# A change to a kernel

A Trainium2 kernel in Tile. Each change is traced through the code before it is run; then its result is given, and at the end why.

## The reference

~~~python
import jax, jax.numpy as jnp
from jax import lax
import numpy as np
D_MODEL = 1024
BATCH = 1
SEQ = 512
DEPTH = 2
N_A = DEPTH // 2
N_B = DEPTH - N_A
N_HEADS = 16
HEAD_DIM = D_MODEL // N_HEADS
D_FF = 2816
CONV_WIDTH = 31
Q_BLOCK = 128
RMS_EPS = 1e-6
LN_EPS = 1e-5
HALF_STEP = 0.5
kernel_name = "conformer_conv_stickbreaking_yoco"
def rms_norm(x, g):
    xf = x.astype(jnp.float32)
    y = xf * lax.rsqrt(jnp.mean(xf * xf, axis=-1, keepdims=True) + RMS_EPS)
    return (y * g.astype(jnp.float32)).astype(x.dtype)
def layer_norm(x, g, b):
    xf = x.astype(jnp.float32)
    mu = jnp.mean(xf, axis=-1, keepdims=True)
    xc = xf - mu
    var = jnp.mean(xc * xc, axis=-1, keepdims=True)
    y = xc * lax.rsqrt(var + LN_EPS) * g.astype(jnp.float32) + b.astype(jnp.float32)
    return y.astype(x.dtype)
def swiglu_ffn(x, w_gate, w_up, w_down):
    return (jax.nn.silu(x @ w_gate) * (x @ w_up)) @ w_down
def conformer_conv(x, w_pw1, b_pw1, w_dw, b_dw, ln_g, ln_b, w_pw2, b_pw2):
    h = x @ w_pw1 + b_pw1
    a, gate = jnp.split(h, 2, axis=-1)
    h = a * jax.nn.sigmoid(gate)
    h = lax.conv_general_dilated(
        h, w_dw[:, None, :].astype(h.dtype),
        window_strides=(1,), padding=[(CONV_WIDTH - 1, 0)],
        dimension_numbers=('NWC', 'WIO', 'NWC'),
        feature_group_count=D_MODEL) + b_dw
    h = jax.nn.silu(layer_norm(h, ln_g, ln_b))
    return h @ w_pw2 + b_pw2
def split_heads(t):
    b, s, _ = t.shape
    return t.reshape(b, s, N_HEADS, HEAD_DIM).transpose(0, 2, 1, 3)
def stick_breaking_attention(q, k, v):
    s_len = q.shape[2]
    scale = HEAD_DIM ** -0.5
    outs = []
    for blk in range(s_len // Q_BLOCK):
        start = blk * Q_BLOCK
        end = start + Q_BLOCK
        qb = q[:, :, start:end]
        kb = k[:, :, :end]
        vb = v[:, :, :end]
        z = jnp.einsum('bhqd,bhkd->bhqk', qb, kb, preferred_element_type=jnp.float32) * scale
        t_pos = jnp.arange(start, end)[:, None]
        s_pos = jnp.arange(end)[None, :]
        causal = s_pos < t_pos
        log_beta = jax.nn.log_sigmoid(z)
        log_one_minus = jnp.where(causal, jax.nn.log_sigmoid(-z), 0.0)
        log_remain = lax.cumsum(log_one_minus, axis=3, reverse=True) - log_one_minus
        weights = jnp.where(causal, jnp.exp(log_beta + log_remain), 0.0)
        outs.append(jnp.einsum('bhqk,bhkd->bhqd', weights.astype(vb.dtype), vb))
    return jnp.concatenate(outs, axis=2)
def setup_inputs(seed: int = 0) -> dict:
    key = jax.random.key(seed)
    ks = jax.random.split(key, 32)
    f32 = jnp.float32
    def w(k, shape, fan_in):
        return jax.random.normal(k, shape, f32) * (fan_in ** -0.5)
    def gain(k, shape):
        return 1.0 + 0.02 * jax.random.normal(k, shape, f32)
    def bias(k, shape):
        return 0.01 * jax.random.normal(k, shape, f32)
    D, F = D_MODEL, D_FF
    return {
        "x": jax.random.normal(ks[0], (BATCH, SEQ, D), f32),
        "ffn1_norm": gain(ks[1], (DEPTH, D)),
        "ffn1_w_gate": w(ks[2], (DEPTH, D, F), D),
        "ffn1_w_up": w(ks[3], (DEPTH, D, F), D),
        "ffn1_w_down": w(ks[4], (DEPTH, F, D), F),
        "mix_norm": gain(ks[5], (DEPTH, D)),
        "ffn2_norm": gain(ks[6], (DEPTH, D)),
        "ffn2_w_gate": w(ks[7], (DEPTH, D, F), D),
        "ffn2_w_up": w(ks[8], (DEPTH, D, F), D),
        "ffn2_w_down": w(ks[9], (DEPTH, F, D), F),
        "conv_w_pw1": w(ks[10], (N_A, D, 2 * D), D),
        "conv_b_pw1": bias(ks[11], (N_A, 2 * D)),
        "conv_w_dw": w(ks[12], (N_A, CONV_WIDTH, D), CONV_WIDTH),
        "conv_b_dw": bias(ks[13], (N_A, D)),
        "conv_ln_g": gain(ks[14], (N_A, D)),
        "conv_ln_b": bias(ks[15], (N_A, D)),
        "conv_w_pw2": w(ks[16], (N_A, D, D), D),
        "conv_b_pw2": bias(ks[17], (N_A, D)),
        "kv_norm": gain(ks[18], (D,)),
        "w_kv": w(ks[19], (D, 2 * D), D),
        "attn_w_q": w(ks[20], (N_B, D, D), D),
        "attn_w_o": w(ks[21], (N_B, D, D), D),
        "final_norm": gain(ks[22], (D,)),
    }
def reference(x, ffn1_norm, ffn1_w_gate, ffn1_w_up, ffn1_w_down, mix_norm,
              ffn2_norm, ffn2_w_gate, ffn2_w_up, ffn2_w_down,
              conv_w_pw1, conv_b_pw1, conv_w_dw, conv_b_dw, conv_ln_g, conv_ln_b,
              conv_w_pw2, conv_b_pw2, kv_norm, w_kv, attn_w_q, attn_w_o, final_norm):
    b, s, d = x.shape
    h = x
    k_shared = None
    v_shared = None
    for layer in range(DEPTH):
        h = h + HALF_STEP * swiglu_ffn(rms_norm(h, ffn1_norm[layer]),
                                       ffn1_w_gate[layer], ffn1_w_up[layer], ffn1_w_down[layer])
        u = rms_norm(h, mix_norm[layer])
        if layer < N_A:
            i = layer
            h = h + conformer_conv(u, conv_w_pw1[i], conv_b_pw1[i], conv_w_dw[i], conv_b_dw[i],
                                   conv_ln_g[i], conv_ln_b[i], conv_w_pw2[i], conv_b_pw2[i])
        else:
            i = layer - N_A
            q = split_heads(u @ attn_w_q[i])
            o = stick_breaking_attention(q, k_shared, v_shared)
            o = o.transpose(0, 2, 1, 3).reshape(b, s, d)
            h = h + o @ attn_w_o[i]
        h = h + HALF_STEP * swiglu_ffn(rms_norm(h, ffn2_norm[layer]),
                                       ffn2_w_gate[layer], ffn2_w_up[layer], ffn2_w_down[layer])
        if layer == N_A - 1:
            kv = rms_norm(h, kv_norm) @ w_kv
            k_flat, v_flat = jnp.split(kv, 2, axis=-1)
            k_shared = split_heads(k_flat)
            v_shared = split_heads(v_flat)
    return rms_norm(h, final_norm)
_drawn_inputs = setup_inputs
def setup_inputs(seed=0):
    import zlib
    import numpy as np
    out = dict(_drawn_inputs(seed))
    spreads = {}
    factors = {'ffn1_norm': 4.834,
     'mix_norm': 4.086,
     'ffn2_norm': 5.833,
     'conv_b_pw1': 23.042,
     'conv_b_dw': 17.168,
     'conv_ln_g': 15.023,
     'conv_ln_b': 28.951,
     'conv_b_pw2': 20.68,
     'kv_norm': 17.689,
     'final_norm': 7.973}
    for name, (base, spread) in spreads.items():
        noise = np.random.default_rng([zlib.crc32(name.encode()), seed]).standard_normal(out[name].shape)
        drawn = base * np.exp(spread * noise) if base else spread * noise
        out[name] = __import__('jax').numpy.asarray(drawn.astype(out[name].dtype))
    for name, factor in factors.items():
        out[name] = (out[name] * factor).astype(out[name].dtype)
    return out
~~~

## The kernel

This version passes the check below.

~~~python
from contextlib import ExitStack
import concourse.bass as bass
from concourse import mybir
from concourse._compat import with_exitstack
F32 = mybir.dt.float32
I32 = mybir.dt.int32
BF16 = mybir.dt.bfloat16
F32R = mybir.dt.float32r
AF = mybir.ActivationFunctionType
ALU = mybir.AluOpType
PSUM = bass.MemoryType.PSUM
P = 128
D = 1024
T = 512
F = 2816
NC = D // P
NF = F // P
THIRDS = ((0, 8), (8, 16), (16, 22))
HEADS = 16
HD = 64
KW = 31
PAD = KW - 1
RMS_EPS = 1e-6
LN_EPS = 1e-5
MASKED = -1e30
SL_POOL = (1,)
WL_POOL = (1,)
UNIT = 1024
_COLS = [
    ("ffn1_0", NC), ("ffn1_1", NC), ("mix_0", NC), ("mix_1", NC), ("ffn2_0", NC), ("ffn2_1", NC),
    ("kv", NC), ("final", NC), ("b_pw1", 2 * NC), ("b_dw", NC), ("ln_g", NC), ("ln_b", NC),
    ("b_pw2", NC), ("w_dw", NC * KW),
]
OFF, NPAR = {}, 0
for _n, _c in _COLS:
    OFF[_n] = NPAR
    NPAR += _c
PE_TAPS = [8, 5, 6, 4, 10, 9, 8, 15]
POOL_TAPS = [15, 10, 11, 12, 15, 11, 7, 5]
AHEAD = 30
E_BUFS = 6
GL_BUFS = 5
GS_BUFS = 3
PR_BUFS = 3
LN_POOL = tuple(range(8))
WARM = 10
CHAINED = 0
T0 = (0, 128, 256, 256)
HALVES = ((slice(0, HD), slice(HD, P)), (slice(HD, P), slice(0, HD)))
PROJECTIONS = (
    (("v", 0), ("kq", 0)), (("kq", 1), ("kq", 2)), (("v", 1),), (("kq", 3), ("kq", 4)), (("v", 2),),
    (("kq", 5), ("kq", 6)), (("v", 3),), (("kq", 7),),
)
GROUPS = ((2, 3), (1,), (0,))
DIRECT = 6
Z_BANKS = 4
AV_BANKS = 2
PJ_BANKS = 2
SH_ACT = ()
WH_ACT = ()
@with_exitstack
def decoder_kernel(ctx, tc, xin, gu, dna, dnb, pw1, pw2, kq, wv, wo, out):
    nc = tc.nc
    V, A, G, PE = nc.vector, nc.scalar, nc.gpsimd, nc.tensor
    def pool(c, name, bufs=1, space=None):
        kw = {"space": space} if space is not None else {}
        return c.enter_context(tc.tile_pool(name=name, bufs=bufs, reuse_waits="tile", **kw))
    const = pool(ctx, "const")
    wp = pool(ctx, "wp")
    xp = pool(ctx, "xp")
    tp = pool(ctx, "tp")
    spill = ctx.enter_context(tc.tile_pool(name="spill", bufs=1, space=bass.MemoryType.DRAM))
    A.preload_act_table_set("silu_and_others")
    xpar = const.tile([P, NPAR + NC * T], F32, name="xpar")
    def col(name, c):
        o = OFF[name] + c
        if o >= NC:
            o += NC * T
        return xpar[:, o : o + 1]
    res = [xpar[:, NC + c * T : NC + (c + 1) * T] for c in range(NC)]
    def load(a, b):
        nc.sync.dma_start(xpar[:, a:b], xin[:, a:b])
    def load_x(a, b):
        load(NC + a * T if a else 0, NC + b * T)
    ones = const.tile([P, P], F32, name="ones")
    G.memset(ones, 1.0)
    onesr = const.tile([P, P], F32R, name="onesr")
    V.tensor_copy(onesr, ones)
    onesD = const.tile([P, 1], F32, name="onesD")
    G.memset(onesD, 1.0 / D)
    ident = const.tile([P, P], F32, name="ident")
    G.affine_select(
        out=ident, in_=ones, compare_op=ALU.is_equal, fill=0.0, base=0,
        pattern=[[-1, P]], channel_multiplier=1,
    )
    def split(dst_hi, dst_lo, src):
        ins = A.copy(dst_hi, src)
        V.tensor_sub(dst_lo, src, dst_hi.bitcast(F32))
        return ins
    def weight_order():
        def feed_forward(i):
            for third, (f0, f1) in enumerate(THIRDS):
                for f in range(f0, f1):
                    yield gu[i, f, 0]
                    yield gu[i, f, 1]
                for d in range(NC):
                    yield dna[i, third, d] if third < 2 else dnb[i, d]
        yield from feed_forward(0)
        for c in range(NC):
            yield pw1[c, 0]
            yield pw1[c, 1]
        for d in range(NC):
            yield pw2[d]
        yield from feed_forward(1)
        yield from feed_forward(2)
        for step in PROJECTIONS:
            for what, i in step:
                src = wv[i] if what == "v" else kq[i]
                yield src[0]
                yield src[1]
        for d in range(NC):
            yield wo[d]
        yield from feed_forward(3)
    order = weight_order()
    ready = []
    count = [0]
    def fetch(parts=1, then=None):
        src = next(order, None)
        if src is None:
            return
        n, i = src.shape[-1], count[0]
        count[0] += 1
        raw = wp.tile([P, UNIT], F32, name=f"raw{i}", tag="raw", bufs=3)
        hi = wp.tile([P, UNIT], F32R, name=f"whi{i}", tag="whi", bufs=3)
        lo = wp.tile([P, UNIT], F32R, name=f"wlo{i}", tag="wlo", bufs=3)
        step = n // parts
        for a in range(0, n, step):
            sl = slice(a, a + step)
            nc.sync.dma_start(raw[:, sl], src[:, sl])
            if a == 0 and then is not None:
                then()
            split(hi[:, sl], lo[:, sl], raw[:, sl])
        ready.append((hi, lo))
    def unit():
        w = ready.pop(0)
        fetch()
        return w
    def mm3(ps, w, x, first, last):
        PE.matmul(ps, w[0], x[0], start=first, stop=False)
        PE.matmul(ps, w[0], x[1], start=False, stop=False)
        PE.matmul(ps, w[1], x[0], start=False, stop=last)
    def at(pair, a, n):
        return pair[0][:, a : a + n], pair[1][:, a : a + n]
    def spread(ps, small, name, out_t=None, tag="ss", bufs=1, on_act=False):
        parts = tp.tile([P, 8], F32R, name=f"dp_{name}", tag="dp", bufs=1)
        V.tensor_copy(parts[:, :4], small)
        V.tensor_sub(parts[:, 4:], small, parts[:, :4].bitcast(F32))
        pb = ps.tile([P, T], F32, name=f"pb_{name}", tag=tag, bufs=bufs)
        for h in range(2):
            dg = tp.tile([P, T], F32R, name=f"dg_{name}_{h}", tag="sq", bufs=2)
            for b in range(4):
                one = parts[:, 4 * h + b : 4 * h + b + 1].bitcast(F32)
                if on_act:
                    A.activation(dg[:, b * P : (b + 1) * P], ident, AF.Copy, scale=one)
                else:
                    V.tensor_scalar_mul(dg[:, b * P : (b + 1) * P], ident, one)
            PE.matmul(pb, onesr, dg, start=h == 0, stop=h == 1)
        if out_t is None:
            return pb
        A.copy(out_t, pb)
        return out_t
    def token_sums(dst, *src):
        for b in range(4):
            for i, x in enumerate(src):
                PE.matmul(dst[:, b : b + 1], x[:, b * P : (b + 1) * P], onesD,
                          start=i == 0, stop=i == len(src) - 1)
    def inv_root(y, v, name):
        t = tp.tile([P, 4], F32, name=f"rt_{name}", tag="rt", bufs=1)
        V.tensor_scalar(y.bitcast(I32), v.bitcast(I32), 1, None, op0=ALU.logical_shift_right)
        V.tensor_scalar(
            y.bitcast(I32), y.bitcast(I32), -1, 0x5F3759DF, op0=ALU.mult, op1=ALU.add
        )
        for _ in range(3):
            V.tensor_mul(t, y, y)
            V.scalar_tensor_tensor(t, v, -0.5, t, op0=ALU.mult, op1=ALU.mult)
            V.scalar_tensor_tensor(y, t, 1.5, y, op0=ALU.add, op1=ALU.mult)
    class Norm:
        def __init__(self, name, gain, pool=None, apart=False):
            self.name, self.gain, self.pool = name, gain, pool or xp
            self.x = [None] * NC
            self.acc = tp.tile([P, T], F32, name=f"acc_{name}", tag="acc", bufs=1)
            self.n = 0
            self.parts, self.apart = [self.acc], apart
        def chunk(self, c, squares=True):
            if self.gain is not None:
                hi = self.pool.tile([P, T], F32R, name=f"xhi_{self.name}_{c}", tag="xhi", bufs=NC)
                lo = self.pool.tile([P, T], F32R, name=f"xlo_{self.name}_{c}", tag="xlo", bufs=NC)
                g = col(self.gain, c)
                A.activation(hi, res[c], AF.Copy, scale=g)
                V.scalar_tensor_tensor(
                    lo, res[c], g, hi.bitcast(F32), op0=ALU.mult, op1=ALU.subtract
                )
                self.x[c] = (hi, lo)
            if squares:
                self.square(c)
        def square(self, c):
            if self.n == 0:
                A.activation(self.acc, res[c], AF.Square)
            else:
                sq = tp.tile([P, T], F32, name=f"sq_{self.name}_{c}", tag="sq", bufs=2)
                A.activation(sq, res[c], AF.Square)
                if self.apart and self.n == NC - 1:
                    self.parts.append(sq)
                else:
                    V.tensor_add(self.acc, self.acc, sq)
            self.n += 1
        def factor(self, ps, tags=("ss", "ss"), copy=True, bufs=1):
            ss = ps.tile([P, 4], F32, name=f"ss_{self.name}", tag=tags[0], bufs=bufs)
            token_sums(ss, *self.parts)
            small = tp.tile([P, 4], F32, name=f"rs_{self.name}", tag="rs", bufs=1)
            v = tp.tile([P, 4], F32, name=f"v_{self.name}", tag="v", bufs=1)
            V.tensor_scalar_add(v, ss, RMS_EPS)
            inv_root(small, v, self.name)
            r = tp.tile([P, T], F32, name=f"r_{self.name}", tag="r", bufs=1) if copy else None
            return spread(ps, small, self.name, r, tag=tags[1], bufs=bufs)
    last = [None]
    def ffn(idx, norm, done, early=None):
        with ExitStack() as c:
            hp = pool(c, f"hid{idx}")
            ps = pool(c, f"ps{idx}", space=PSUM)
            rb = norm.factor(ps) if idx else None
            for third, (f0, f1) in enumerate(THIRDS):
                hid = []
                for f in range(f0, f1):
                    n = f"{idx}_{f}"
                    pt = []
                    for o in range(2):
                        w = unit()
                        pp = ps.tile([P, T], F32, name=f"pg{n}_{o}", tag="ps", bufs=7)
                        for k in range(NC):
                            mm3(pp, at(w, k * P, P), norm.x[k], k == 0, k == NC - 1)
                        pt.append(pp)
                    if rb is None:
                        for k in range(NC):
                            norm.square(k)
                        rb = norm.factor(ps)
                    tg = hp.tile([P, T], F32, name=f"tg{n}", tag="tg", bufs=2)
                    tu = hp.tile([P, T], F32, name=f"tu{n}", tag="tu", bufs=2)
                    V.tensor_mul(tg, pt[0], rb)
                    last[0] = A.activation(tg, tg, AF.Silu)
                    V.tensor_mul(tu, pt[1], rb)
                    V.tensor_mul(tu, tu, tg)
                    hi = hp.tile([P, T], F32R, name=f"hhi{n}", tag="hhi", bufs=8)
                    lo = hp.tile([P, T], F32R, name=f"hlo{n}", tag="hlo", bufs=8)
                    split(hi, lo, tu)
                    hid.append((hi, lo))
                    if early is not None and f == f0:
                        early(third, rb)
                for d in range(NC):
                    w = unit()
                    pd = ps.tile([P, T], F32, name=f"pd{idx}_{third}_{d}", tag="ps", bufs=7)
                    for j in range(f1 - f0):
                        mm3(pd, at(w, j * P, P), hid[j], j == 0, j == f1 - f0 - 1)
                    V.scalar_tensor_tensor(
                        res[d], pd, 0.5, res[d], op0=ALU.mult, op1=ALU.add
                    )
                    if third == 2:
                        done(d)
    if WARM:
        with ExitStack() as c:
            wm = pool(c, "wm")
            ps = pool(c, "pswm", space=PSUM)
            wz = wm.tile([P, T], BF16, name="wz")
            V.memset(wz, 0.0)
            pw = ps.tile([P, T], F32, name="pw")
            for k in range(WARM):
                PE.matmul(pw, wz[:, :P], wz, start=True, stop=True)
    n_f1 = Norm("f1_0", "ffn1_0")
    load_x(0, 1)
    fetch(parts=2, then=lambda: load_x(1, 2))
    load_x(2, 4)
    load_x(4, 6)
    load_x(6, 8)
    for c in range(NC):
        n_f1.chunk(c, squares=False)
    fetch()
    load(NC + NC * T, NPAR + NC * T)
    fetch()
    n_mix = Norm("mix_0", "mix_0")
    l0 = ctx.enter_context(ExitStack())
    x2 = pool(l0, "x2")
    conv = l0.enter_context(ExitStack())
    dg = pool(conv, "dg")
    wdl = dg.tile([P, NC * KW], F32, name="wdl")
    wdh = dg.tile([P, NC * KW], F32R, name="wdh")
    o = OFF["w_dw"]
    wdw = xpar[:, o + NC * T : o + NC * T + NC * KW]
    V.tensor_copy(wdh, wdw)
    V.tensor_sub(wdl, wdw, wdh.bitcast(F32))
    diags = {}
    def diagonal(p, ch, t, tag, bufs):
        q = ch * KW + t
        dh = p.tile([P, P], F32R, name=f"dh{q}", tag=f"{tag}h", bufs=bufs)
        dl = p.tile([P, P], F32R, name=f"dl{q}", tag=f"{tag}l", bufs=bufs)
        A.activation(dh, ident, AF.Copy, scale=wdh[:, q : q + 1].bitcast(F32))
        A.activation(dl, ident, AF.Copy, scale=wdl[:, q : q + 1])
        return dh, dl
    def early_diagonals(third, r):
        todo = [(ch, t) for ch in range(NC) for t in range(PE_TAPS[ch])][:AHEAD]
        for ch, t in todo[third::3]:
            diags[ch, t] = diagonal(dg, ch, t, "d", AHEAD)
    ffn(0, n_f1, n_mix.chunk, early=early_diagonals)
    n_f2 = Norm("f2_0", "ffn2_0", x2)
    with ExitStack() as c:
        cv = pool(c, "cv")
        ps = pool(c, "pscv", space=PSUM)
        mshift = cv.tile([P, P], F32R, name="mshift")
        V.tensor_scalar_mul(mshift, ones, -1.0 / P)
        rb = n_mix.factor(ps)
        y = []
        ws = [x2.tile([P, T], F32, name=f"ws{k}", tag="xlo", bufs=NC) for k in range(NC)]
        dsum = cv.tile([P, T], F32, name="dsum")
        dsq = cv.tile([P, T], F32, name="dsq")
        y0h = cv.tile([P, T], F32R, name="y0h")
        def gated(ch):
            pt = []
            for o in range(2):
                w = unit()
                pp = ps.tile([P, T], F32, name=f"pa{ch}_{o}", tag="ps", bufs=4)
                for k in range(NC):
                    mm3(pp, at(w, k * P, P), n_mix.x[k], k == 0, k == NC - 1)
                pt.append(pp)
            ta, tg = ws[ch % 2], ws[2 + ch % 2]
            V.tensor_mul(ta, pt[0], rb)
            V.tensor_mul(tg, pt[1], rb)
            A.activation(tg, tg, AF.Sigmoid, bias=col("b_pw1", NC + ch))
            gl = cv.tile([P, PAD + T], F32, name=f"gl{ch}", tag="gl", bufs=GL_BUFS)
            V.memset(gl[:, :PAD], 0.0)
            V.scalar_tensor_tensor(
                gl[:, PAD:], ta, col("b_pw1", ch), tg, op0=ALU.add, op1=ALU.mult
            )
            glh = cv.tile([P, PAD + T], F32R, name=f"glh{ch}", tag="glh", bufs=GS_BUFS)
            gll = cv.tile([P, PAD + T], F32R, name=f"gll{ch}", tag="gll", bufs=GS_BUFS)
            ins = split(glh, gll, gl)
            return gl, glh, gll, ins
        sums = squares = None
        def depthwise(ch, gl, glh, gll, ins):
            nonlocal sums, squares
            n_pe, n_pool = PE_TAPS[ch], POOL_TAPS[ch]
            pc = ps.tile([P, T], F32, name=f"pc{ch}", tag="pc", bufs=3)
            for t in range(n_pe):
                d = diags.get((ch, t))
                if d is None:
                    with tc.issue_after(ins.ins):
                        d = diagonal(cv, ch, t, "e", E_BUFS)
                mm3(pc, d, (glh[:, t : t + T], gll[:, t : t + T]), t == 0,
                    ch == 0 and t == n_pe - 1)
            if ch > 0:
                PE.matmul(pc, mshift, y0h, start=False, stop=True)
            accp, accd = ws[4 + ch % 2], ws[6 + ch % 2]
            for t in range(n_pe, n_pe + n_pool):
                q = ch * KW + t
                dst = accp
                if t > n_pe:
                    dst = cv.tile([P, T], F32, name=f"pr{q}", tag="pr", bufs=PR_BUFS)
                x, g = gl[:, t : t + T], col("w_dw", q)
                if t > n_pe:
                    A.activation(dst, x, AF.Copy, scale=g)
                    G.tensor_add(accp, accp, dst)
                else:
                    A.activation(dst, x, AF.Identity, scale=g, bias=col("b_dw", ch))
            acc = accp if ch < CHAINED else None
            for t in range(n_pe + n_pool, KW):
                q = col("w_dw", ch * KW + t)
                x = gl[:, t : t + T]
                if acc is None:
                    V.tensor_scalar_mul(accd, x, q)
                else:
                    V.scalar_tensor_tensor(accd, x, q, acc, op0=ALU.mult, op1=ALU.add)
                acc = accd
            yc = x2.tile([P, T], F32, name=f"y{ch}", tag="xhi", bufs=NC)
            V.tensor_add(yc, pc, accd)
            if ch >= CHAINED:
                V.tensor_add(yc, yc, accp)
            if ch == 0:
                A.copy(y0h, yc)
                pm = ps.tile([P, T], F32, name="pm", tag="pc", bufs=3)
                PE.matmul(pm, mshift, y0h, start=True, stop=True)
                V.tensor_add(yc, yc, pm)
                V.tensor_copy(dsum, yc)
                A.activation(dsq, yc, AF.Square)
            else:
                sq = tp.tile([P, T], F32, name=f"sqy{ch}", tag="sq", bufs=2)
                last[0] = A.activation(sq, yc, AF.Square)
                if ch < NC - 1:
                    V.tensor_add(dsum, dsum, yc)
                    V.tensor_add(dsq, dsq, sq)
                else:
                    sums, squares = (dsum, yc), (dsq, sq)
            y.append(yc)
        gs = gated(0)
        for ch in range(NC):
            nxt = gated(ch + 1) if ch + 1 < NC else None
            depthwise(ch, *gs)
            gs = nxt
        with tc.issue_after(last[0].ins):
            A.preload_act_table_set("silu_and_others")
        sm = cv.tile([P, 16], F32, name="sm")
        mean, var, root = sm[:, 0:4], sm[:, 4:8], sm[:, 8:12]
        ms = ps.tile([P, 4], F32, name="ms", tag="ss", bufs=1)
        token_sums(ms, *sums)
        V.tensor_copy(mean, ms)
        lm = spread(ps, mean, "lm", tag="pc", bufs=3, on_act=True)
        lms = ws[0]
        A.copy(lms, lm)
        ms = ps.tile([P, 4], F32, name="mq", tag="ps", bufs=4)
        token_sums(ms, *squares)
        V.tensor_mul(root, mean, mean)
        V.tensor_sub(var, ms, root)
        V.tensor_scalar(var, var, 0.0, LN_EPS, op0=ALU.max, op1=ALU.add)
        inv_root(root, var, "ln")
        lr = spread(ps, root, "lr", tag="pc", bufs=3)
        s = []
        for ch in range(NC):
            if ch in LN_POOL:
                G.tensor_sub(y[ch], y[ch], lms)
            else:
                V.tensor_sub(y[ch], y[ch], lm)
        for ch in range(NC):
            V.tensor_mul(y[ch], y[ch], lr)
            A.activation(y[ch], y[ch], AF.Silu, scale=col("ln_g", ch), bias=col("ln_b", ch))
            hi = xp.tile([P, T], F32R, name=f"shi{ch}", tag="xhi", bufs=NC)
            lo = xp.tile([P, T], F32R, name=f"slo{ch}", tag="xlo", bufs=NC)
            split(hi, lo, y[ch])
            s.append((hi, lo))
        for d in range(NC):
            w = unit()
            pp = ps.tile([P, T], F32, name=f"pp{d}", tag="ps", bufs=4)
            for k in range(NC):
                mm3(pp, at(w, k * P, P), s[k], k == 0, k == NC - 1)
            V.scalar_tensor_tensor(
                res[d], pp, col("b_pw2", d), res[d], op0=ALU.add, op1=ALU.add
            )
            n_f2.chunk(d)
    conv.close()
    n_f1 = Norm("f1_1", "ffn1_1")
    ffn(1, n_f2, n_f1.chunk)
    l0.close()
    with ExitStack() as c1:
        kvp = pool(c1, "kvp")
        kvx = []
        def kv_input(third, r):
            if third:
                return
            for c in range(NC):
                t = tp.tile([P, T], F32, name=f"kvt{c}", tag="sq", bufs=2)
                V.scalar_tensor_tensor(t, res[c], col("kv", c), r, op0=ALU.mult, op1=ALU.mult)
                hi = kvp.tile([P, T], F32R, name=f"kvh{c}", tag="hi", bufs=NC)
                lo = kvp.tile([P, T], F32R, name=f"kvl{c}", tag="lo", bufs=NC)
                split(hi, lo, t)
                kvx.append((hi, lo))
        n_mix = Norm("mix_1", "mix_1")
        ffn(2, n_f1, n_mix.chunk, early=kv_input)
        away = spill.tile([P, NC * T], F32, name="away")
        for c in range(NC):
            nc.sync.dma_start(away[:, c * T : (c + 1) * T], res[c])
        ov = res
        with ExitStack() as c:
            ap = pool(c, "at")
            ps = pool(c, "psat", space=PSUM)
            ntri = ap.tile([P, P], F32R, name="ntri")
            none = ap.tile([P, P], F32R, name="none")
            tri = ap.tile([P, P], F32, name="tri", tag="a", bufs=3)
            G.affine_select(
                out=tri, in_=ones, compare_op=ALU.is_ge, fill=0.0, base=0,
                pattern=[[-1, P]], channel_multiplier=1,
            )
            V.tensor_scalar_mul(ntri, tri, -1.0)
            identb = ap.tile([P, P], BF16, name="identb")
            V.tensor_copy(identb, ident)
            mask = ap.tile([P, T], BF16, name="mask")
            V.memset(mask, 0.0)
            V.tensor_scalar_mul(mask[:, :P], tri, MASKED)
            V.tensor_scalar_mul(mask[:, 256:384], ones, MASKED)
            V.tensor_scalar_mul(mask[:, 384:], tri, MASKED)
            V.tensor_scalar_mul(none, ones, -1.0)
            swap = ap.tile([P, P], F32R, name="swap")
            V.tensor_copy(swap[:, :HD], ident[:, HD:])
            V.tensor_copy(swap[:, HD:], ident[:, :HD])
            rq = []
            keys, values = {}, {}
            def project_values(i):
                w = [unit() for h in range(2)]
                for p in (2 * i, 2 * i + 1):
                    values[p] = ap.tile([P, 4, 4, HD], F32R, name=f"vs{p}", tag="vs", bufs=4)
                for b in range(4):
                    pv = ps.tile([P, T], F32, name=f"pv{i}_{b}", tag="pj", bufs=PJ_BANKS)
                    for k in range(NC):
                        x = at(kvx[k], b * P, P)
                        m = at(w[k // 4], (k % 4) * 256, 256)
                        mm3(pv[:, :256], x, m, k == 0, k == NC - 1)
                    for q in range(2):
                        vs = values[2 * i + q]
                        sl = pv[:, q * P : (q + 1) * P].rearrange("p (e d) -> p e d", e=2)
                        A.copy(vs[:, b, 0::3, :], sl)
                        V.tensor_sub(vs[:, b, 1:3, :], sl, vs[:, b, 0::3, :].bitcast(F32))
            def project_keys(p):
                w = unit()
                pk = ps.tile([P, T], F32, name=f"pk{p}", tag="pj", bufs=PJ_BANKS)
                for k in range(NC):
                    mm3(pk, at(w, k * P, P), kvx[k], k == 0, k == NC - 1)
                ks = [ap.tile([P, T], F32R, name=f"ks{p}_{e}", tag=f"ks{e}", bufs=3) for e in range(2)]
                kl = ap.tile([P, T], F32R, name=f"kl{p}", tag="kl", bufs=1)
                for e, (own, other) in enumerate(HALVES):
                    A.copy(ks[e][own, :], pk[own, :])
                    V.tensor_sub(kl[own, :], pk[own, :], ks[e][own, :].bitcast(F32))
                    nc.sync.dma_start(ks[e][other, :].bitcast(F32), kl[own, :].bitcast(F32))
                w = unit()
                pq = ps.tile([P, T], F32, name=f"pq{p}", tag="pj", bufs=PJ_BANKS)
                for k in range(NC):
                    mm3(pq, at(w, k * P, P), n_mix.x[k], k == 0, k == NC - 1)
                if not rq:
                    rq.append(n_mix.factor(ps, ("z", "z"), bufs=Z_BANKS))
                    V.tensor_scalar_mul(rq[0], rq[0], HD ** -0.5)
                t = tp.tile([P, T], F32, name=f"qt{p}", tag="sq", bufs=2)
                V.tensor_mul(t, pq, rq[0])
                qs = [ap.tile([P, T], F32R, name=f"qs{p}_{e}", tag=f"qs{e}", bufs=3) for e in range(2)]
                ql = ap.tile([P, T], F32R, name=f"ql{p}", tag="ql", bufs=3)
                for e, (own, other) in enumerate(HALVES):
                    A.copy(qs[e][own, :], t[own, :])
                    nc.sync.dma_start(qs[e][other, :].bitcast(F32), qs[e][own, :].bitcast(F32))
                    V.tensor_sub(ql[own, :], t[own, :], qs[e][own, :].bitcast(F32))
                keys[p] = (ks, qs, ql)
            def head(p, e):
                vs = values[p]
                ks, qs, ql = keys[p]
                h = 2 * p + e
                rows = HALVES[e][0]
                z = []
                for g, blocks in enumerate(GROUPS):
                    zt = ps.tile([P, T], F32, name=f"z{h}_{g}", tag="z", bufs=Z_BANKS)
                    n = sum(T - T0[i] for i in blocks)
                    if g == 0:
                        PE.matmul(zt, identb, mask, start=True, stop=False)
                    o = 0
                    for i in blocks:
                        m, blk = T - T0[i], slice(i * P, (i + 1) * P)
                        PE.matmul(zt[:, o : o + m], ks[e][:, blk], qs[e][:, T0[i] :],
                                  start=g > 0, stop=False)
                        PE.matmul(zt[:, o : o + m], ks[e][rows, blk], ql[rows, T0[i] :],
                                  start=False, stop=i == 3)
                        o += m
                    if g > 0:
                        PE.matmul(zt[:, :P], identb, mask[:, :P], start=False, stop=True)
                    z.append(zt[:, :n])
                def add(dst, st, pair, a, b):
                    for m in pair:
                        PE.matmul(dst, st, m[:, a:b], start=False, stop=True,
                                  skip_group_check=True)
                pav = ps.tile([P, T], F32, name=f"av{h}", tag="av", bufs=AV_BANKS)
                later, behind = None, []
                for g, blocks in enumerate(GROUPS):
                    n = z[g].shape[-1]
                    a = ap.tile([P, n], F32, name=f"a{h}_{g}", tag="a", bufs=3)
                    A.activation(a, z[g], AF.Abs)
                    A.activation(a, a, AF.Exp, scale=-1.0)
                    A.activation(a, a, AF.Ln, bias=1.0)
                    V.scalar_tensor_tensor(a, z[g], 0.0, a, op0=ALU.max, op1=ALU.add)
                    sh = ap.tile([P, n], F32R, name=f"sh{h}_{g}", tag=f"sh{g}", bufs=1)
                    sl = ap.tile([P, n], F32R, name=f"sl{h}_{g}", tag=f"sl{g}", bufs=1)
                    (A.copy if g in SH_ACT else V.tensor_copy)(sh, a)
                    (G if g in SL_POOL else V).tensor_sub(sl, a, sh.bitcast(F32))
                    add(z[g], ntri, (sh, sl), 0, n)
                    if g == 0:
                        add(z[g][:, :256], none, (sh, sl), 256, 512)
                    if p >= DIRECT:
                        for at0, o, pair, m in behind:
                            add(z[g][:, at0 - T0[blocks[0]] :], none, pair, o, o + m)
                        if g == 0:
                            behind += [(256, 0, (sh, sl), 256), (256, 256, (sh, sl), 256)]
                        else:
                            behind.append((128, 0, (sh, sl), 384))
                    else:
                        if g > 0:
                            m = later[0]
                            add(z[g][:, n - m :], none, later[2], 0, m)
                        if g == 0:
                            G.tensor_add(a[:, :256], a[:, :256], a[:, 256:])
                        elif g == 1:
                            G.tensor_add(a[:, n - m :], a[:, n - m :], later[1])
                        if g < 2:
                            m = (256, 384)[g]
                            V.tensor_copy(sh[:, :m], a[:, :m])
                            G.tensor_sub(sl[:, :m], a[:, :m], sh[:, :m].bitcast(F32))
                            later = (m, a[:, :m], (sh, sl))
                    w = ap.tile([P, n], F32, name=f"w{h}_{g}", tag="w", bufs=2)
                    A.activation(w, z[g], AF.Exp)
                    wh = ap.tile([P, n], F32R, name=f"wh{h}_{g}", tag="wh", bufs=2)
                    wl = ap.tile([P, n], F32R, name=f"wl{h}_{g}", tag="wl", bufs=2)
                    (A.copy if g in WH_ACT else V.tensor_copy)(wh, w)
                    (G if g in WL_POOL else V).tensor_sub(wl, w, wh.bitcast(F32))
                    o = 0
                    for i in blocks:
                        dst, sl_ = pav[:, T0[i] :], slice(o, o + T - T0[i])
                        o += T - T0[i]
                        v = vs[:, i, 2 * e : 2 * e + 2, :]
                        PE.matmul(dst, v, wh[:, sl_], start=g == 0 and o == 256,
                                  stop=False, skip_group_check=True)
                        PE.matmul(dst, v, wl[:, sl_], start=False, stop=i == 0,
                                  skip_group_check=True)
                other = HALVES[e][1]
                low = ap.tile([P, T], F32R, name=f"low{h}", tag="w", bufs=2)
                A.copy(low[other, :], pav[other, :])
                PE.matmul(pav, swap[other, :], low[other, :], start=False, stop=True,
                          skip_group_check=True)
                A.copy(ov[p][rows, :], pav[rows, :])
            with tc.issue_after(last[0].ins):
                table = A.preload_act_table_set("natural_log_exp_and_others")
            with tc.issue_after(table.ins):
                for p in range(-1, NC):
                    if p >= 0:
                        head(p, 0)
                        head(p, 1)
                    for what, i in PROJECTIONS[p + 1] if p < NC - 1 else ():
                        (project_values if what == "v" else project_keys)(i)
            n_f2 = Norm("f2_1", "ffn2_1")
            ox = []
            for p in range(NC):
                hi = kvp.tile([P, T], F32R, name=f"oh{p}", tag="hi", bufs=NC)
                lo = kvp.tile([P, T], F32R, name=f"ol{p}", tag="lo", bufs=NC)
                split(hi, lo, ov[p])
                ox.append((hi, lo))
                nc.sync.dma_start(res[p], away[:, p * T : (p + 1) * T])
            for d in range(NC):
                w = unit()
                pp = ps.tile([P, T], F32, name=f"po{d}", tag="pj", bufs=PJ_BANKS)
                for k in range(NC):
                    mm3(pp, at(w, k * P, P), ox[k], k == 0, k == NC - 1)
                V.tensor_add(res[d], pp, res[d])
                n_f2.chunk(d)
    n_out = Norm("out", None, apart=True)
    ffn(3, n_f2, n_out.chunk)
    with ExitStack() as c:
        fp = pool(c, "fp")
        ps = pool(c, "psf", space=PSUM)
        r = n_out.factor(ps, ("ss", "pb"), copy=False)
        rs = fp.tile([P, T], F32, name="rs")
        A.copy(rs, r)
        for d in (6, 0, 7, 1, 2, 3, 4, 5):
            o = fp.tile([P, T], F32, name=f"out{d}")
            g = col("final", d)
            if d >= 6:
                A.activation(o, res[d], AF.Copy, scale=g)
                G.tensor_mul(o, o, rs)
            else:
                V.scalar_tensor_tensor(o, res[d], g, r, op0=ALU.mult, op1=ALU.mult)
            (nc.sync if d % 2 else nc.scalar).dma_start(out[:, d, :], o)
def _lay(a):
    import numpy as np
    k, m = a.shape
    return np.ascontiguousarray(a.reshape(k // P, P, m // P, P).transpose(2, 1, 0, 3)).reshape(m // P, P, k)
def _col(a):
    import numpy as np
    a = np.asarray(a).reshape(-1, P)
    return a.T
def kernel(**inputs):
    import numpy as np
    import concourse.bacc as _bacc
    import concourse.tile as _tile
    from concourse.bass_utils import run_bass_kernel_spmd as _run
    i = {k: np.asarray(v) for k, v in inputs.items()}
    par = np.concatenate(
        [
            _col(i["ffn1_norm"][0]), _col(i["ffn1_norm"][1]), _col(i["mix_norm"][0]),
            _col(i["mix_norm"][1]), _col(i["ffn2_norm"][0]), _col(i["ffn2_norm"][1]),
            _col(i["kv_norm"]), _col(i["final_norm"]), _col(i["conv_b_pw1"][0]),
            _col(i["conv_b_dw"][0]), _col(i["conv_ln_g"][0]), _col(i["conv_ln_b"][0]),
            _col(i["conv_b_pw2"][0]),
            i["conv_w_dw"][0].reshape(KW, NC, P).transpose(2, 1, 0).reshape(P, NC * KW),
        ],
        axis=1,
    )
    order = [("ffn1", 0), ("ffn2", 0), ("ffn1", 1), ("ffn2", 1)]
    gu = np.stack(
        [np.stack([_lay(i[f"{n}_w_{m}"][l]) for m in ("gate", "up")], axis=1) for n, l in order]
    )
    dn = [_lay(i[f"{n}_w_down"][l]) for n, l in order]
    dna = np.stack([np.stack([w[:, :, 0:1024], w[:, :, 1024:2048]]) for w in dn])
    dnb = np.stack([w[:, :, 2048:] for w in dn])
    pw1 = _lay(i["conv_w_pw1"][0])
    pw1 = np.stack([pw1[:NC], pw1[NC:]], axis=1)
    pw2 = _lay(i["conv_w_pw2"][0])
    kq = np.stack([_lay(i["w_kv"][:, :D]), _lay(i["attn_w_q"][0])], axis=1)
    wv = i["w_kv"][:, D:].reshape(2, 4, P, 4, 256).transpose(3, 0, 2, 1, 4).reshape(4, 2, P, UNIT)
    wo = _lay(i["attn_w_o"][0])
    xT = i["x"][0].T.reshape(NC, P, T).transpose(1, 0, 2).reshape(P, NC * T)
    xin = np.concatenate([par[:, :NC], xT, par[:, NC:]], axis=1)
    named = dict(xin=xin, gu=gu, dna=dna, dnb=dnb, pw1=pw1, pw2=pw2, kq=kq, wv=wv, wo=wo)
    nc = _bacc.Bacc("TRN2", target_bir_lowering=False, num_devices=1)
    arrays, args = {}, []
    for name, a in named.items():
        a = np.ascontiguousarray(a)
        arrays[f"in_{name}_dram"] = a
        args.append(
            nc.dram_tensor(f"in_{name}_dram", a.shape, mybir.dt.from_np(a.dtype), kind="ExternalInput").ap()
        )
    args.append(nc.dram_tensor("out_0_dram", (P, NC, T), F32, kind="ExternalOutput").ap())
    with _tile.TileContext(nc, schedule_with_timeline_sim=True) as tc:
        decoder_kernel(tc, *args)
    r = _run(nc, [arrays], core_ids=[0])
    o = r.results[0]["out_0_dram"]
    return np.ascontiguousarray(o.transpose(1, 0, 2).reshape(D, T).T).reshape(1, T, D)
~~~

## The check

Each version is built for the chip and then run in the instruction-level simulator with its race detector on. The run must end, and the outputs must be finite and agree with the reference within bounds. A version can fail by a data race, a semaphore race, a deadlock, NaN or inf, wrong values, a read of memory that it has not written, or a refusal by the build. The simulator fills memory that was never written with NaN and refuses most reads of bytes that still belong to an earlier tile. Tile gives a tile its slot at its first write; tiles of one tag take their slots in the order in which the code first writes them, while other ready work may be reordered; a deadlock over slots is found when the kernel is built.

## Change 1, to the kernel above

~~~diff
--- before.py
+++ after.py
@@ -170,10 +170,10 @@
         A.copy(out_t, pb)
         return out_t
     def token_sums(dst, *src):
-        for b in range(4):
-            for i, x in enumerate(src):
+        for i, x in enumerate(src):
+            for b in range(4):
                 PE.matmul(dst[:, b : b + 1], x[:, b * P : (b + 1) * P], onesD,
-                          start=i == 0, stop=i == len(src) - 1)
+                          start=i == 0, stop=i == len(src) - 1, skip_group_check=True)
     def inv_root(y, v, name):
         t = tp.tile([P, 4], F32, name=f"rt_{name}", tag="rt", bufs=1)
         V.tensor_scalar(y.bitcast(I32), v.bitcast(I32), 1, None, op0=ALU.logical_shift_right)
~~~

### Trace

1. The diff has one hunk, in `token_sums`.
 - The loop nest is swapped: source `i` is now outer and token block `b` inner. The matmul operands and the flags `start=i == 0, stop=i == len(src) - 1` are unchanged.
 - `skip_group_check=True` is added to the matmul.
 - It touches the PSUM tile passed as `dst` (`ss_*`, `ms`, `mq`, each `[P, 4]` F32), columns 0..3. No tag, shape, pool or DMA changes.

2. Operands and shape. Each matmul has the stationary `x[:, b*P:(b+1)*P]`, 128 by 128, the moving `onesD` `[P, 1]`, and the output `dst[:, b:b+1]` on 128 partitions, one fp32 column. None of this moved. The added keyword is already passed to `PE.matmul` in `head` (`add` and the `pav` matmuls), so it is a known argument. No refusal follows from the operands.

3. Calls with one source. `factor` calls `token_sums(ss, *self.parts)`, and for `f1_0`, `mix_0`, `f2_0`, `f1_1`, `mix_1` and `f2_1`, `self.parts` is `[self.acc]` because `apart=False`. Then i = 0 only, and b = 0, 1, 2, 3 each run with start=True, stop=True. Both nests issue the same four matmuls in the same order. Each overwrites its own column, and the data of the other columns stays, since a start clears bits and not data. These calls are unaffected.

4. Calls with two sources. There are three: `token_sums(ms, *sums)` with `sums = (dsum, yc)`, `token_sums(ms, *squares)` with `(dsq, sq)`, both set at `ch == NC - 1`, and `n_out.factor` with `Norm("out", None, apart=True)`, whose `parts` becomes `[acc, sq]` at `self.n == NC - 1`.

5. Old order for two sources: column 0 start then column 0 accumulate, column 1 start then column 1 accumulate, and so on. Each group closes before the next start, so a clear by the next start harms nothing that is still to be added.

6. New order by hand:
 - i=0, b=0: start=True clears the bits, writes column 0, sets bit 0.
 - i=0, b=1: start=True, writes column 1. Does this clear touch column 0? The Trainium skill's page on PSUM says that a first-flag matmul clears the written bits over the whole 2 KiB bank on every quadrant its output covers, whatever columns it writes. All four columns lie in one bank (16 bytes of one tile), and the output covers all four quadrants. Bit 0 is cleared; the data remains.
 - i=0, b=2 clears bits 0 and 1; b=3 clears bits 0, 1 and 2 and sets bit 3.
 - i=1, b=0: start=False, bit 0 is clear, so column 0 is overwritten with the second source alone. b=1 and b=2 likewise.
 - i=1, b=3: bit 3 is still set, so column 3 accumulates properly.

 Could the bits be set again in between by another write? No other matmul writes that tile between the two passes, and two live tiles never share a bank. The loss stands on every schedule.

7. Does something stop this before the values are used? `skip_group_check=True` drops the group check on these matmuls, and the same page says the chip raises no error for a cleared group. So the run continues with wrong sums.

8. Size of the error. For `ms`, tokens 0..383 get the sum of chunk 7 alone in place of all eight chunks. For `mq` likewise, only chunk 7's squares count, about an eighth, so `root` is too large by roughly a factor of 2.8 and the mean is wrong. In `n_out` the sum of squares for tokens 0..383 holds only the last chunk's, so the final output is scaled by about 2.8 there. That last error hits the output directly.

9. Could it become NaN or inf first? In the layer norm, `var` passes `op0=ALU.max` with 0 and adds `LN_EPS`, so `inv_root` sees a positive number. For `n_out`, squares are non-negative plus `RMS_EPS`. All columns are written before `V.tensor_copy(mean, ms)`, so no unwritten read. Values stay finite.

10. Ordering. All eight matmuls are on the tensor engine in issue order, and the reads of `ms` and `ss` by the vector engine are still dependent on the tile. No new race, no new wait, no slot change: `sq`, `yc`, `acc` and `dsq` are read by the same set of instructions. `dst` is still first written by b=0, i=0. No deadlock arises.

11. Weighing. One fault is found and it is certain: in the three two-source sums, columns 0 to 2 lose the first source. Nothing earlier fails, since the group check is skipped for these matmuls and the values are finite. The forecast is finite, wrong output for three quarters of the tokens, through the layer norm and again through the final norm.

Verdict before the run: it gives wrong values (chance of passing: 3 in 100).

### Result

The version gave wrong values.

~~~text
output 0 (1, 512, 1024): relative error 1.958e+00 (under 2e-2 is asked for); farthest at (0, 20, 141): -114.08706665039062 for -21.051958084106445
~~~

## Trying a fix

Step 6 found it: the starts for b=1..3 clear column 0's bit. Token 20 of (0, 20, 141) uses column 0, hence -114.08706665939062 for -21.051958084106445 and relative error 1.958e+00. The repair must keep one start per bank, on the first matmul.

~~~diff
--- before.py
+++ after.py
@@ -174,5 +174,5 @@
             for b in range(4):
                 PE.matmul(dst[:, b : b + 1], x[:, b * P : (b + 1) * P], onesD,
-                          start=i == 0, stop=i == len(src) - 1, skip_group_check=True)
+                          start=i == 0 and b == 0, stop=i == len(src) - 1, skip_group_check=True)
     def inv_root(y, v, name):
         t = tp.tile([P, 4], F32, name=f"rt_{name}", tag="rt", bufs=1)
~~~

The only start clears the bank's bits. Columns 1 to 3 are then overwritten by the first source, and the second source adds in all four. One-source calls get the same values. The b=0 start must stay first in the queue, though the columns are disjoint; Tile gives two TensorE instructions on one bank of a tile queue order. `pav` already relies on start=False over clear bits. No tile, slot or matmul count changes. Chance of passing: 91 in 100.

The patched version passed the check.

The pass confirms that the sums come right when only the first of the matmuls starts; the patched version was not run on a chip. The patch cures the fault and gives up nothing of the change: the nest stays swapped. No other place needs mending. The value -114.08706665939062 in the try is a miscopy: the message reports -114.08706665039062. "The repair must keep one start per bank" is too strong: on trn2 a VectorE memset of `dst` to 0.0 and no start would also do.

## Why change 1 failed

The rule is the one in the Trainium skill's PSUM page: a start clears the written bits, not the data, over the whole bank on the quadrants its output covers, so groups that are open together there may have only one start, on the first matmul issued. Before the change, each column's group was finished before the next start. By that page trn2 clears bits in the same way and raises no error, so a chip would give wrong sums too (not run).

The trace in hindsight. The forecast was right and reached by the true cause; step 6 decided it, by following the written bits column by column. One step is false. Step 11 says "wrong output for three quarters of the tokens". The broken layer norm feeds the hidden state that the weights `kq` and `wv` project into keys and values, and causal attention lets tokens 384 to 511 read keys and values of tokens 0 to 383. Every token is thus reached; three quarters is only the share of columns hit directly (3 of 4 in each sum). The results settle that no build check stopped the failing version, that its values stayed finite, and that the patched version, with `skip_group_check=True` kept, gives right values. The factor of about 2.8 in step 8 is a rough estimate that the message does not isolate.

To carry over. When a loop swap interleaves accumulation groups that share a PSUM bank and quadrants, follow the written bits through each start: only the first matmul there may carry it, and a skipped group check gives no warning.
